# Ordering of the GpSimd key copies in a strided-attention kernel: planner fallback to gate waits, a turn token, and second-half key copies moved to VectorE

A Trainium2 kernel in Tile, reviewed for correctness before it was run.

## The reference

~~~python
import numpy as np
def setup_inputs():
    batch, heads, seq, dim = (8, 12, 1024, 64)
    return {'Q': np.random.randn(batch, heads, seq, dim).astype(np.float32), 'K': np.random.randn(batch, heads, seq, dim).astype(np.float32), 'V': np.random.randn(batch, heads, seq, dim).astype(np.float32), 'stride': 64}
def reference(Q: np.ndarray, K: np.ndarray, V: np.ndarray, stride: int) -> np.ndarray:
    batch, heads, seq, dim = Q.shape
    scale = 1.0 / np.sqrt(dim)
    result = np.zeros_like(V)
    for i in range(seq):
        attend_positions = np.arange(0, seq, stride)
        q = Q[:, :, i:i + 1, :].copy()
        k = K[:, :, attend_positions, :].copy()
        v = V[:, :, attend_positions, :].copy()
        scores = np.einsum('bhqd,bhkd->bhqk', q, k) * scale
        weights = np.exp(scores - np.max(scores, axis=-1, keepdims=True))
        weights = weights / (np.sum(weights, axis=-1, keepdims=True) + 1e-10)
        result[:, :, i, :] = np.einsum('bhqk,bhkd->bhqd', weights, v)[:, :, 0, :]
    return result.astype(np.float32)
import numpy as _np_drawn
_drawn = setup_inputs
def setup_inputs():
    _np_drawn.random.seed(228257001)
    return _drawn()
~~~

## The kernel before

This version failed with a data race:

~~~text
RaceCondition: Serialization hazard (Pool instruction with Q7 core 0 reading SBUF partitions 32-47 then Pool instruction with Q7 core 2 reading SBUF partitions 32-47): the earlier instruction is Pool instruction #15 and engine Pool is only synchronized with Pool instructions through #13 when the current instruction issues; two Q7 cores both reading, or both writing, the same 16 SBUF partitions at the same time can corrupt data and hang the Pool engine (seen on trn2 hardware). Make the Pool engine wait for the earlier instruction's completion before it issues the current one.
Earlier instruction:
I-150 :  PL TensorCopy out=[dt.bfloat16@k_t_92_set+691312:[[7200, 32], [576, 4], [144, 2], [1, 16]]] in=[dt.bfloat16@k_r_93_set+24608:[[768, 32], [64, 4], [1, 2], [2, 16]]] 
Current instruction:
I-154 :  PL TensorCopy wait:S[at_q0]>=16 out=[dt.bfloat16@qb0_76_set:[[2048, 128], [1, 1024]]] in=[dt.float32@qn0_66_set:[[2048, 128], [1, 1024]]]  update:S[gate_cast]++1
~~~

~~~python
import dataclasses
import math
from contextlib import ExitStack
import concourse.bass as bass
import concourse.tile as tile
from concourse import bass_utils, mybir
from concourse._compat import with_exitstack
FP32 = mybir.dt.float32
BF16 = mybir.dt.bfloat16
I16 = mybir.dt.int16
I32 = mybir.dt.int32
AF = mybir.ActivationFunctionType
ALU = mybir.AluOpType
def _ap_with(ap: bass.AP, new_ap, extra_offset: int = 0) -> bass.AP:
    return dataclasses.replace(
        ap, ap=[list(p) for p in new_ap], offset=ap.offset + extra_offset
    )
def _copy(nc, out: bass.AP, in_: bass.AP):
    sides = [
        mybir.BassSymbolicTensorAccessPattern(
            ap=side.ap, dtype=side.dtype, bass_ap=side,
            is_dma=True, for_custom_bir_dma=True,
        )
        for side in (in_, out)
    ]
    return nc.sync.add_instruction(
        mybir.InstDMACopy(
            name=nc.get_next_instruction_name(), engine=mybir.EngineType.SP,
            ins=sides[:1], outs=sides[1:], queue="qSPDynamicHW",
            mode="Copy",
        )
    )
class Program:
    ENGINES = ("PE", "DVE", "ACT", "POOL", "SP")
    def __init__(self, nc, tc):
        self.nc, self.tc, self.ops = nc, tc, []
        self.writer, self.readers = {}, {}
    def op(self, engine, fn, reads=(), writes=(), after=(), lane=None, gate=None, gates=(), looped=False, last=False):
        i = len(self.ops)
        deps, own = set(after), set()
        for k in reads:
            deps.add(self.writer.get(k))
            own.add(self.writer.get(k))
        for k in writes:
            deps.update(self.readers.get(k, ()))
            deps.add(self.writer.get(k))
            own.add(self.writer.get(k))
        deps.discard(None)
        for k in reads:
            self.readers.setdefault(k, []).append(i)
        for k in writes:
            self.writer[k], self.readers[k] = i, []
        self.ops.append(dict(
            engine=engine, fn=fn, lane=lane or engine, deps=deps, own=own,
            gate=gate, gates=gates, last=last, looped=looped or engine == "PE",
        ))
        return i
    def plan(self):
        known = {e: {} for e in self.ENGINES}
        before = {e: {} for e in self.ENGINES}
        signals = set()
        carriers = {}
        for i, o in enumerate(self.ops):
            if o["gate"]:
                carriers.setdefault(o["gate"], []).append(i)
        def learn(e, d):
            for k, v in self.ops[d]["done"].items():
                known[e][k] = max(known[e].get(k, -1), v)
        for i, o in enumerate(self.ops):
            e, waits = o["engine"], []
            for gate, n in o["gates"]:
                assert carriers[gate][n - 1] < i, (i, gate, n)
                learn(e, carriers[gate][n - 1])
            for d in sorted(o["deps"], reverse=True):
                p = self.ops[d]
                if p["lane"] == e and (e == "PE" or d not in o["own"]):
                    continue
                if known[e].get(p["lane"], -1) >= d:
                    continue
                assert not o["looped"], ("needs more gates", i, e, d, p["lane"])
                while self.ops[d]["gate"]:
                    d = next(j for j in range(d + 1, i) if self.ops[j]["lane"] == p["lane"])
                waits.append(d)
                learn(e, d)
            o["waits"] = waits
            signals.update(waits)
            done = dict(known[e])
            if o["lane"] == e:
                for k, v in before[e].items():
                    done[k] = max(done.get(k, -1), v)
                before[e] = done
            done[o["lane"]] = i
            o["done"] = done
        counts = {}
        for i, o in enumerate(self.ops):
            transfer = o["lane"] != o["engine"]
            o["step"] = 16 if transfer else int(i in signals or o["engine"] == "PE" or o["last"])
            if o["gate"]:
                assert not transfer and i not in signals, (i, o)
                o["step"] = 0
            assert o["step"] or o["gate"] or not o["looped"], (i, o)
            if o["step"]:
                counts[o["lane"]] = counts.get(o["lane"], 0) + o["step"]
            o["count"] = counts.get(o["lane"], 0)
        return counts, list(carriers)
    def emit(self, loops):
        nc = self.nc
        engines = {
            "PE": nc.tensor, "DVE": nc.vector, "ACT": nc.scalar,
            "POOL": nc.gpsimd, "SP": nc.sync,
        }
        counts, names = self.plan()
        sems = {lane: self.tc.alloc_semaphore(f"at_{lane}") for lane in counts}
        gates = {name: self.tc.alloc_semaphore(f"gate_{name}") for name in names}
        with self.tc.tile_critical(no_gpsimd_drain=True):
            for e in ("ACT", "DVE", "POOL"):
                engines[e].addr_align(128, max_nops=0)
            for o in self.ops:
                if o["looped"]:
                    continue
                for gate, n in o["gates"]:
                    engines[o["engine"]].wait_ge(gates[gate], n)
                for d in o["waits"]:
                    p = self.ops[d]
                    engines[o["engine"]].wait_ge(sems[p["lane"]], p["count"])
                r = o["fn"]()
                if o["gate"]:
                    r.then_inc(gates[o["gate"]], 1)
                elif o["step"]:
                    r.then_inc(sems[o["lane"]], o["step"])
            nc.sync.wait_ge(sems["POOL"], counts["POOL"])
            for loop in loops:
                loop(sems, gates)
        return [(sems[lane], n) for lane, n in counts.items() if lane.startswith("out")]
@with_exitstack
def kernel_body(
    ctx: ExitStack,
    tc: tile.TileContext,
    Q: bass.AP,
    K: bass.AP,
    V: bass.AP,
    stride: int,
    out: bass.AP,
):
    nc = tc.nc
    B, H, S, D = Q.shape
    NK = S // stride
    scale = 1.0 / math.sqrt(D)
    P = 128
    HG = 4
    NG = B * H // HG
    NC = NG // 2
    SD = S * D
    KW = P + NK
    TURN = 4
    ROUNDS = 8
    assert B * H == NG * HG and S == 1024 and D == 64 and NK == 16 and NG % TURN == NG % ROUNDS == 0
    QBUFS = 10
    OBUFS = 8
    LAST = 1
    sb = ctx.enter_context(tc.tile_pool(name="sb", bufs=1))
    ps = ctx.enter_context(tc.tile_pool(name="ps", bufs=1, space=bass.MemoryType.PSUM))
    edge = sb.tile([P, 32], FP32, name="edge")
    k_raw = sb.tile([P, NC, D], FP32, name="k_raw")
    v_raw = sb.tile([P, NC, D], FP32, name="v_raw")
    k_bf = sb.tile([P, NC, D], BF16, name="k_bf")
    identity = sb.tile([P, P], BF16, name="identity")
    qn = [sb.tile([P, 32 * D], FP32, name=f"qn{i}") for i in range(QBUFS)]
    qb = [sb.tile([P, 32 * D], BF16, name=f"qb{i}") for i in range(2)]
    out_sb = [sb.tile([P, 4, 8, D], FP32, name=f"out_sb{i}") for i in range(OBUFS)]
    qt = [sb.tile([P, 32 * D], BF16, name=f"qt{i}") for i in range(2)]
    rec = [sb.tile([P, 8, 4], FP32, name=f"rec{i}") for i in range(2)]
    w_all = sb.tile([P, 2, 8, P], BF16, name="w_all")
    v_all = sb.tile([P, 4, 4 * D + 4], BF16, name="v_all")
    w_bufs, v_bufs = [w_all[:, i] for i in range(2)], [v_all[:, i] for i in range(4)]
    k_t = sb.tile([P, NG + 1, 2, KW], BF16, name="k_t")
    k_r = sb.tile([P, NC, D], BF16, name="k_r")
    v_bf = sb.tile([P, NC, D], BF16, name="v_bf")
    v_rep = sb.tile([P, NC, 2, D], BF16, name="v_rep")
    perm_v = sb.tile([P, 2, 2, 2, 2, NK], BF16, name="perm_v")
    s_sel = sb.tile([P, 4], BF16, name="s_sel")
    mask = sb.tile([P, 4, D], BF16, name="mask")
    sc_ps = [ps.tile([P, 512], FP32, name=f"sc{i}") for i in range(2)]
    o_ps = [ps.tile([P, 3, 512], FP32, name=f"o{i}") for i in range(2)]
    prog = Program(nc, tc)
    op = prog.op
    stored = {}
    blocks = ((0, 3), (3, 2), (5, 3))
    def load(g):
        n = P if g < 2 else 32
        op("SP", lambda: _copy(
            nc, qn[g % QBUFS],
            _ap_with(Q, [[HG * SD // n, n], [1, HG * SD // n]], g * HG * SD),
        ), writes=[f"qn{g % QBUFS}{h}" for h in range(2)], lane=f"q{g % QBUFS}")
    kv_src = [[stride * D, P], [2 * HG * SD, NC], [1, D]]
    def load_rows(name, tile_, src, lane):
        op("SP", lambda: nc.sync.dma_start(tile_, _ap_with(src, kv_src)),
           writes=[name], lane=lane)
    load_rows("k_raw", k_raw, K, f"out{OBUFS - 2}")
    load(0)
    load_rows("v_raw", v_raw, V, f"out{OBUFS - 1}")
    for g in range(1, QBUFS):
        load(g)
    op("POOL", lambda: nc.gpsimd.memset(identity, 0.0), writes=["identity"])
    op("POOL", lambda: nc.gpsimd.affine_select(
        out=identity, in_=identity, compare_op=ALU.not_equal, fill=1.0, base=0,
        pattern=[[-1, P]], channel_multiplier=1,
    ), reads=["identity"], writes=["identity"])
    id_v = identity.rearrange("p (c b a k) -> p c b a k", c=2, b=2, a=2)
    for c in range(2):
        for a in range(2):
            op("POOL", lambda c=c, a=a: nc.gpsimd.tensor_copy(
                out=perm_v[:, c, a],
                in_=id_v[:, c, :, a].unsqueeze(2).to_broadcast([P, 2, 2, NK]),
            ), reads=["identity"], writes=[f"perm{c}{a}"])
    op("DVE", lambda: nc.vector.memset(k_t, 0.0),
       writes=[f"k_t{m}{c}{s}" for m in range(2) for c in range(2) for s in range(4)],
       gate="scaled")
    op("DVE", lambda: nc.vector.memset(w_all, 0.0),
       writes=[f"w{i}{a}" for i in range(2) for a in range(2)], gate="scaled")
    op("DVE", lambda: nc.vector.tensor_reduce(
        out=s_sel, in_=identity.rearrange("p (h s k) -> p s h k", h=2, s=4),
        op=ALU.max, axis=mybir.AxisListType.XY,
    ), reads=["identity"], writes=["s_sel"])
    op("POOL", lambda: nc.gpsimd.tensor_copy(
        out=v_all[:, :, 4 * D :], in_=s_sel.unsqueeze(1).to_broadcast([P, 4, 4])
    ), reads=["s_sel"], writes=["ones"])
    op("POOL", lambda: nc.gpsimd.tensor_copy(
        out=mask, in_=s_sel.unsqueeze(2).to_broadcast([P, 4, D])
    ), reads=["s_sel"], writes=["mask"])
    halves = (slice(0, 4), slice(4, NC))
    def key_rows(m):
        part = halves[m]
        op("ACT", lambda: nc.scalar.copy(k_bf[:, part], k_raw[:, part]),
           reads=["k_raw"], writes=[f"k_bf{m}"])
        op("DVE", lambda: nc.vector.transpose(
            k_r[:, part].rearrange("p n d -> p (n d)").bitcast(I32),
            k_bf[:, part].rearrange("p n d -> p (n d)").bitcast(I32),
        ), reads=[f"k_bf{m}"], writes=[f"k_r{m}"])
    def keys(m, c, s):
        part = halves[m]
        src, dst, col = 32 * (2 * c + s % 2), 32 * (2 * (s % 2) + s // 2), NK + 32 * s
        e, fn = ("POOL", nc.gpsimd.tensor_copy) if m or s >= 2 else ("ACT", nc.scalar.copy)
        op(e, lambda: fn(
            k_t[dst : dst + 32, 2 * part.start + c : 2 * part.stop : 2, :, col : col + NK],
            k_r[src : src + 32, part].rearrange(
                "p n (a k f) -> p a n f k", a=2, f=2
            )[:, s // 2],
        ), reads=[f"k_r{m}"] + ["mask"] * (e == "POOL"),
           writes=[f"k_t{m}{c}{s}"], gate="copied" if (m, c, s) == (0, 1, 1) else None)
    def value_sums(n):
        rows = o_ps[n][:, 0:2, 0 : NC // 2 * D].rearrange("p c (n d) -> p c n d", d=D)
        for c in range(2):
            r = nc.tensor.matmul(
                rows[:, c], lhsT=perm_v[:, c].rearrange("p a b e k -> p (a b e k)"),
                rhs=v_bf[:, 6 * n : 6 * n + 6], start=True, stop=True,
            )
        return r
    def value_rows(n):
        op("PE", None, reads=["v_bf"] + [f"perm{c}{a}" for c in range(2) for a in range(2)],
           writes=[f"o{n}"], gates=[("masked", 1)], gate="out")
        rows = o_ps[n][:, 0:2, 0 : NC // 2 * D].rearrange("p c (n d) -> p c n d", d=D)
        op("DVE", lambda: nc.vector.tensor_copy(
            out=v_rep[:, 6 * n : 6 * n + 6].rearrange("p n c d -> p c n d"), in_=rows
        ), reads=[f"o{n}"], writes=[f"v_rep{n}"], gates=[("out", n + 1)])
    def values(g):
        v = v_bufs[g % 4]
        op("POOL", lambda: nc.gpsimd.tensor_tensor(
            out=v[:, 0 : 4 * D].rearrange("p (s d) -> p s d", s=4), in0=mask,
            in1=v_rep[:, g // 2, g % 2].unsqueeze(1).to_broadcast([P, 4, D]),
            op=ALU.mult,
        ), reads=["mask", "v_rep0", "v_rep1"], writes=[f"v{g % 4}"], gate="masked")
    half = 16 * D
    def cast(g):
        q, b = qn[g % QBUFS], qb[g % 2]
        op("ACT", lambda: nc.scalar.copy(b[:, half:], q[:, half:]),
           reads=[f"qn{g % QBUFS}1"], writes=[f"qb{g % 2}1"])
        op("POOL", lambda: nc.gpsimd.tensor_copy(out=b[:, 0:half], in_=q[:, 0:half]),
           reads=[f"qn{g % QBUFS}0"] + [f"qb{g % 2}1"] * (g >= 2),
           writes=[f"qb{g % 2}0"], gate="cast")
    def turn_over(g):
        return nc.vector.transpose(qt[g % 2].bitcast(I32), qb[g % 2].bitcast(I32))
    def transpose(g):
        k_in = {0: "00", 1: "01", 8: "10", 9: "11"}.get(g)
        op("DVE", lambda: turn_over(g),
           reads=[f"qb{g % 2}0", f"qb{g % 2}1"] + [f"k_t{k_in}{s}" for s in range(4) if k_in],
           writes=[f"qt{g % 2}"], gate="turned", gates=[("cast", g + 1)], looped=g >= 2)
    def scores(g):
        s = g % 2
        op("PE", None,
           reads=[f"qt{g % 2}"] + [f"k_t{int(min(g, NG - 1) >= 8)}{g % 2}{i}" for i in range(4)],
           writes=[f"sc{s}0", f"sc{s}1"], gates=[("turned", g + 1)])
        if g == NG:
            return
        sc, w = sc_ps[s], w_bufs[g % 2]
        for a in range(2):
            wa = w[64 * a : 64 * a + 64]
            op("ACT", lambda a=a, wa=wa: nc.scalar.activation(
                out=_ap_with(wa, [wa.ap[0], [P, 8], [1, 2], [2, 32]], extra_offset=64 * a),
                in_=sc[64 * a : 64 * a + 64].rearrange("p (t x q) -> p t x q", t=8, x=2),
                func=AF.Exp, bias=0.0, scale=scale,
            ), reads=[f"sc{s}{a}"], writes=[f"w{g % 2}{a}"], gate="raised" if a else None,
               after=[stored[g - OBUFS]] if a and g >= OBUFS else [])
    def parts(g, c):
        i0, n = blocks[c]
        r = rec[g % 2][:, i0 : i0 + n]
        o = o_ps[(3 * g + c) % 2][:, 0:n, 0 : 4 * D].rearrange("p i (s d) -> p i s d", s=4)
        to = out_sb[g % OBUFS][:, :, i0 : i0 + n].rearrange("p s i d -> p i s d")
        return r, o, to, r.unsqueeze(3).to_broadcast([P, n, 4, D])
    def outputs(g, c):
        t = (3 * g + c) % 2
        o_key, to_key = f"o{(3 * g + c) % 2}", f"out{g % OBUFS}{c}"
        op("PE", None, reads=[f"w{g % 2}0", f"w{g % 2}1", f"v{g % 4}", "ones"], writes=[o_key],
           gates=[
               [("raised", g + 1), ("masked", g + 2), ("scaled", 2 * g + 2)],
               [("copied", g + 1)], [("scaled", 2 * g + 3)],
           ][c], gate="out")
        r, o, to, by = parts(g, c)
        r_key = f"rec{g % 2}{c}"
        sums = op("DVE", None, reads=[o_key], writes=[r_key], gates=[("out", 3 * g + c + 3)],
                  gate="own" if c < 2 else None, looped=True)
        if c < 2:
            op("DVE", None, reads=[o_key, r_key], writes=[to_key], gate="scaled",
               gates=[("own", 2 * g + c + 1)], looped=True)
        else:
            op("ACT", lambda: nc.scalar.copy(to, o), reads=[o_key], writes=[to_key, f"copy{g}"],
               after=[sums])
            op("POOL", lambda: nc.gpsimd.tensor_tensor(out=to, in0=to, in1=by, op=ALU.mult),
               reads=[to_key, r_key], writes=[to_key], last=g == NG - 1)
    def send(g):
        o = out_sb[g % OBUFS]
        return _copy(
            nc,
            _ap_with(out, [[16 * D, P], [2 * SD, 2], [1, 16 * D]], g * HG * SD),
            _ap_with(o, [o.ap[0], [1, 1], [1, 32 * D]]),
        )
    def store(g):
        stored[g] = op("SP", lambda: send(g), reads=[f"out{g % OBUFS}{c}" for c in range(3)], lane=f"out{g % OBUFS}")
    key_rows(0)
    key_rows(1)
    for s in range(4):
        keys(0, 0, s)
    cast(0)
    transpose(0)
    for s in range(4):
        keys(0, 1, s)
    scores(0)
    cast(1)
    op("POOL", lambda: nc.gpsimd.tensor_copy(out=v_bf, in_=v_raw), reads=["v_raw"],
       writes=["v_bf"], gate="masked")
    value_rows(0)
    transpose(1)
    value_rows(1)
    values(0)
    values(1)
    cast(2)
    for g in range(NG):
        transpose(g + 2)
        if g + 3 < NG:
            cast(g + 3)
        elif g + 1 < NG:
            op("POOL", lambda: nc.gpsimd.nop(), gate="cast")
        if g + 2 < NG:
            values(g + 2)
        scores(g + 1)
        for c in range(3):
            outputs(g, c)
        if 2 <= g < 6:
            for i in range(2 * g - 4, 2 * g - 2):
                keys(1, i // 4, i % 4)
        if g + 1 < NG:
            op("ACT", lambda: nc.scalar.nop(), reads=[f"copy{g}"], gate="copied")
        if g < NG - LAST:
            store(g)
        if g + QBUFS < NG:
            load(g + QBUFS)
    def dve_stream(sems, gates):
        dve = nc.vector
        with dve.Fori(0, NG // ROUNDS):
            for j in range(ROUNDS):
                dve.wait_ge(gates["cast"], j + 3)
                turn_over(j).then_inc(gates["turned"], 1)
                for c in range(3):
                    r, o, to, by = parts(j, c)
                    dve.wait_ge(gates["out"], 3 * j + c + 3)
                    sums = dve.reciprocal(r, o_ps[(3 * j + c) % 2][:, 0 : blocks[c][1], 4 * D : 4 * D + 4])
                    if c == 2:
                        sums.then_inc(sems["DVE"], 1)
                        continue
                    sums.then_inc(gates["own"], 1)
                    dve.wait_ge(gates["own"], 2 * j + c + 1)
                    dve.tensor_tensor(out=to, in0=o, in1=by, op=ALU.mult).then_inc(gates["scaled"], 1)
            for name, n in (("cast", 1), ("out", 3), ("own", 2)):
                dve.sem_inc(gates[name], -n * ROUNDS)
    def pe_stream(sems, gates):
        pe = nc.tensor
        def score_products(g, k):
            for e in range(2):
                for f in range(2):
                    r = pe.matmul(
                        sc_ps[g % 2], lhsT=k_t[:, k, f, NK * (1 - e) : NK * (1 - e) + P],
                        rhs=_ap_with(
                            qt[g % 2], [qt[g % 2].ap[0], [D, 8], [16 * D, 2], [2, 32]],
                            extra_offset=8 * D * e + f,
                        ),
                        start=e + f == 0, stop=e + f == 2,
                    )
            r.then_inc(sems["PE"], 1)
        pe.wait_ge(gates["turned"], 1)
        score_products(0, 0)
        pe.wait_ge(gates["masked"], 1)
        for n in range(2):
            value_sums(n).then_inc(gates["out"], 1)
        with pe.Fori(0, NG // TURN) as turn:
            for j in range(TURN):
                pe.wait_ge(gates["turned"], j + 2)
                score_products(j + 1, turn * TURN + (j + 1))
                for c, (i0, n) in enumerate(blocks):
                    if c == 0:
                        pe.wait_ge(gates["raised"], j + 1)
                        pe.wait_ge(gates["masked"], j + 2)
                    if c == 1:
                        pe.wait_ge(gates["copied"], j + 1)
                    else:
                        pe.wait_ge(gates["scaled"], 2 * j + 2 + c // 2)
                    for i in range(n):
                        r = pe.matmul(
                            o_ps[(3 * j + c) % 2][:, i, 0 : 4 * D + 4],
                            lhsT=w_bufs[j % 2][:, i0 + i], rhs=v_bufs[j % 4],
                            start=True, stop=True,
                        )
                    r.then_inc(gates["out"], 1)
            for name, n in (("turned", 1), ("raised", 1), ("masked", 1), ("scaled", 2), ("copied", 1)):
                pe.sem_inc(gates[name], -n * TURN)
    pending = prog.emit([dve_stream, pe_stream])
    with tc.tile_critical(sync_engine=mybir.EngineType.DVE, no_gpsimd_drain=True) as landed:
        for sem, n in pending:
            nc.vector.wait_ge(sem, n)
    tc.no_sync_barrier()
    end = send(NG - 1)
    tc.declare_no_dep(end.ins, landed, reason="waits for the older stores alone")
_INS = ['Q', 'K', 'V', 'stride']
_OUTS = [((8, 12, 1024, 64), 'float32')]
_NUMBERS = {'stride': 64}
def kernel(**inputs):
    import numpy as _np
    import concourse.bacc as _bacc
    import concourse.tile as _tile
    from concourse import mybir as _mybir
    from concourse.bass_utils import run_bass_kernel_spmd as _run
    nc = _bacc.Bacc("TRN2", target_bir_lowering=False, num_devices=1)
    arrays, args = {}, []
    for name in _INS:
        if name in _NUMBERS:
            args.append(_NUMBERS[name])
            continue
        a = _np.ascontiguousarray(inputs[name])
        if a.dtype.kind in "iu":
            a = a.astype(_np.int64)
        arrays[f"in_{name}_dram"] = a
        args.append(nc.dram_tensor(f"in_{name}_dram", a.shape, _mybir.dt.from_np(a.dtype), kind="ExternalInput").ap())
    for i, (shape, dtype) in enumerate(_OUTS):
        dt = _mybir.dt.from_np(_np.dtype(dtype))
        args.append(nc.dram_tensor(f"out_{i}_dram", shape, dt, kind="ExternalOutput").ap())
    with _tile.TileContext(nc) as tc:
        kernel_body(tc, *args)
    r = _run(nc, [arrays], core_ids=[0])
    got = tuple(r.results[0][f"out_{i}_dram"] for i in range(len(_OUTS)))
    return got[0]
~~~

## The change

The change removes the overlap between 32-partition Pool key copies and the 128-partition Pool casts that follow them. A "turn" token chains those Pool instructions, and the planner may now wait on a gate semaphore when the awaited operation signals only through its gate. The second-half key copies (`m == 1`) move from Pool inside the main loop to VectorE in the prologue, so only four key copies stay on Pool. Layouts and arithmetic are meant to stay as they were.

~~~diff
--- before.py
+++ after.py
@@ -66,9 +66,9 @@
         def learn(e, d):
             for k, v in self.ops[d]["done"].items():
                 known[e][k] = max(known[e].get(k, -1), v)
         for i, o in enumerate(self.ops):
-            e, waits = o["engine"], []
+            e, waits, gate_waits = o["engine"], [], list(o["gates"])
             for gate, n in o["gates"]:
                 assert carriers[gate][n - 1] < i, (i, gate, n)
                 learn(e, carriers[gate][n - 1])
             for d in sorted(o["deps"], reverse=True):
@@ -77,13 +77,18 @@
                     continue
                 if known[e].get(p["lane"], -1) >= d:
                     continue
                 assert not o["looped"], ("needs more gates", i, e, d, p["lane"])
-                while self.ops[d]["gate"]:
-                    d = next(j for j in range(d + 1, i) if self.ops[j]["lane"] == p["lane"])
-                waits.append(d)
+                while d is not None and self.ops[d]["gate"]:
+                    later = (j for j in range(d + 1, i) if self.ops[j]["lane"] == p["lane"])
+                    d = next(later, None)
+                if d is None:
+                    d = self.ops.index(p)
+                    gate_waits.append((p["gate"], carriers[p["gate"]].index(d) + 1))
+                else:
+                    waits.append(d)
                 learn(e, d)
-            o["waits"] = waits
+            o["waits"], o["gates"] = waits, gate_waits
             signals.update(waits)
             done = dict(known[e])
             if o["lane"] == e:
                 for k, v in before[e].items():
@@ -239,16 +244,19 @@
         ), reads=[f"k_bf{m}"], writes=[f"k_r{m}"])
     def keys(m, c, s):
         part = halves[m]
         src, dst, col = 32 * (2 * c + s % 2), 32 * (2 * (s % 2) + s // 2), NK + 32 * s
-        e, fn = ("POOL", nc.gpsimd.tensor_copy) if m or s >= 2 else ("ACT", nc.scalar.copy)
+        e, fn = (
+            ("DVE", nc.vector.tensor_copy) if m else
+            ("POOL", nc.gpsimd.tensor_copy) if s >= 2 else ("ACT", nc.scalar.copy)
+        )
         op(e, lambda: fn(
             k_t[dst : dst + 32, 2 * part.start + c : 2 * part.stop : 2, :, col : col + NK],
             k_r[src : src + 32, part].rearrange(
                 "p n (a k f) -> p a n f k", a=2, f=2
             )[:, s // 2],
-        ), reads=[f"k_r{m}"] + ["mask"] * (e == "POOL"),
-           writes=[f"k_t{m}{c}{s}"], gate="copied" if (m, c, s) == (0, 1, 1) else None)
+        ), reads=[f"k_r{m}"] + ["mask", "turn"] * (e == "POOL"),
+           writes=[f"k_t{m}{c}{s}"] + ["turn"] * (e == "POOL"), gate="copied" if (m, c, s) == (0, 1, 1) else None)
     def value_sums(n):
         rows = o_ps[n][:, 0:2, 0 : NC // 2 * D].rearrange("p c (n d) -> p c n d", d=D)
         for c in range(2):
             r = nc.tensor.matmul(
@@ -275,14 +283,14 @@
         q, b = qn[g % QBUFS], qb[g % 2]
         op("ACT", lambda: nc.scalar.copy(b[:, half:], q[:, half:]),
            reads=[f"qn{g % QBUFS}1"], writes=[f"qb{g % 2}1"])
         op("POOL", lambda: nc.gpsimd.tensor_copy(out=b[:, 0:half], in_=q[:, 0:half]),
-           reads=[f"qn{g % QBUFS}0"] + [f"qb{g % 2}1"] * (g >= 2),
-           writes=[f"qb{g % 2}0"], gate="cast")
+           reads=[f"qn{g % QBUFS}0"] + [f"qb{g % 2}1"] * (g >= 2) + ["turn"] * (g < 2),
+           writes=[f"qb{g % 2}0"] + ["turn"] * (g < 2), gate="cast")
     def turn_over(g):
         return nc.vector.transpose(qt[g % 2].bitcast(I32), qb[g % 2].bitcast(I32))
     def transpose(g):
-        k_in = {0: "00", 1: "01", 8: "10", 9: "11"}.get(g)
+        k_in = {0: "00", 1: "01"}.get(g)
         op("DVE", lambda: turn_over(g),
            reads=[f"qb{g % 2}0", f"qb{g % 2}1"] + [f"k_t{k_in}{s}" for s in range(4) if k_in],
            writes=[f"qt{g % 2}"], gate="turned", gates=[("cast", g + 1)], looped=g >= 2)
     def scores(g):
@@ -339,12 +347,16 @@
     key_rows(0)
     key_rows(1)
     for s in range(4):
         keys(0, 0, s)
+    for s in range(4):
+        keys(1, 0, s)
     cast(0)
     transpose(0)
     for s in range(4):
         keys(0, 1, s)
+    for s in range(4):
+        keys(1, 1, s)
     scores(0)
     cast(1)
     op("POOL", lambda: nc.gpsimd.tensor_copy(out=v_bf, in_=v_raw), reads=["v_raw"],
        writes=["v_bf"], gate="masked")
@@ -364,11 +376,8 @@
             values(g + 2)
         scores(g + 1)
         for c in range(3):
             outputs(g, c)
-        if 2 <= g < 6:
-            for i in range(2 * g - 4, 2 * g - 2):
-                keys(1, i // 4, i % 4)
         if g + 1 < NG:
             op("ACT", lambda: nc.scalar.nop(), reads=[f"copy{g}"], gate="copied")
         if g < NG - LAST:
             store(g)
~~~

## The check

The check is the build for the chip, then a run in the instruction-level simulator with its race detector on. The run must end, and the outputs must be finite and agree with the reference within bounds. The ways it can end:

A. it passes
B. a data race: two accesses to the same memory (SBUF, PSUM or DRAM) that nothing orders, a PSUM bank conflict among them
C. a semaphore race: a wait that different increments can meet, or an increment or clear that is not ordered with a wait and can change what the wait sees
D. deadlock or hang: instructions wait on each other for ever, whether the build finds the cycle, the simulator stops, or the run times out
E. NaN or inf turns up in an output or on the way
F. wrong values: finite, but they differ from the reference by more than the check allows
G. a read of memory that was never written or still holds another tile's data, or an access out of bounds
H. the build refuses the kernel: no space, an operand or instruction that the hardware rules do not allow, or a check of the builder such as low-precision accumulation
I. the chip stops the program with an error

## The review, before the run

**Pool serialization (the reported race).** The Trainium skill's GPSIMD Engine Reference says consecutive Pool instructions do not synchronise the eight cores.
- The Pool order is now mask copy, keys(0,0,2), keys(0,0,3), cast(0), keys(0,1,2), keys(0,1,3), cast(1).
- keys(0,0,2) waits for `mask`. Each later one has the previous "turn" writer in `own`, so the same-lane skip does not apply.
- After cast(1), every Pool instruction spans 128 partitions from 0, so each core keeps its own 16. Closed.

**New gate fallback.** keys(0,1,2) depends on cast(0), which carries gate `cast`.
- No Pool operation lies between them, so `d` becomes None and the wait is `("cast", 1)`.
- Only cast(0) has incremented the gate by then.
- DVE's `sem_inc(gates[name], -n * ROUNDS)` follows its wait for cast(1), which Pool issues after this wait. The decrement is ordered.
- No other new dependency reaches the fallback.

**Second-half keys on DVE.**
- keys(1,0,0) waits on its own `k_r1` transpose. That also covers the earlier `k_t` memset, and the other copies inherit it.
- PE learns of them through `turned`: keys(1,0,*) precede transpose(0), and keys(1,1,*) precede transpose(1).
- The slice `8+c : 24 : 2` gives 8 entries, matching `k_r[:, 4:12]`. There is one input tensor, so the two-input quadrant hang does not arise.

**Gate counts.**
- `cast`: 24 casts plus 2 nops make 26; DVE waits up to 26.
- `masked`: 1 + 24 = 25; PE's last wait is 25.
- `scaled`: 2 memsets plus 2 per group; waits are 2g+2 and 2g+3.
- `copied`: keys(0,1,1) plus 23 nops make 24; 24 are needed.
- The Pool nops have no wait on cast(23). That is a small semaphore doubt.

**PSUM reuse.** The `o` pair is freed through `scaled` (c = 0, 2) and `copied` (c = 1). `sc` is freed through the ACT exp chain. No new overlap found.

**Layout.** Scores close: the keys' `dst` quadrant 2*(s%2)+s//2 matches the Q head's quadrant, and the `e` shift of 16 columns matches `8 * D * e`. Two later copies do not close.

First, `value_rows` reads `rows` as [P, c=2, n=6, d]. It writes `v_rep[:, 6 * n : 6 * n + 6].rearrange("p n c d -> p n c d")`, which is [P, 6, 2, d].
- That rearrange changes nothing, and an instruction walks both patterns in order.
- Block (n=0, c=1) of `v_rep` is destination block 1. It receives source block 1, which is (c=0, n=1).
- `values(1)` reads `v_rep[:, 0, 1]`, so group 1 gets group 2's V rows.

Second, `parts` has `o` as [P, n, 4, D], from "p i (s d) -> p i s d", and `by` in the same order. But `to` is `.rearrange("p s i d -> p s i d")`, which is [P, 4, n, D].
- `send` needs `out_sb[p, S, t, d]`: flat offset S*512 + t*64 + d, row 16*(p%64) + 8*(S%2) + t.
- For block c=0 (n=3), source (i=0, S=1) is block 1 and lands at (S=0, i=1). The row 8 places into the chunk is stored as row 1.
- Source (i=0, S=3) lands at (S=1, i=0), which belongs to another head pair.
- The ACT copy and Pool multiply for c=2 use the same `to`, so they agree with each other but keep the wrong placement.

Element counts match (768, and 256n per partition). The earlier version emitted these same lines and reached the simulator, so the builder evidently accepts them. Every destination element is still written, so nothing is NaN or unwritten. The result is finite and permuted across rows and heads, far beyond bf16 error. The diff touches neither line, and the earlier run stopped before any output was compared.

**Least trust:** the identity rearranges in `parts` and `value_rows`.

Chances: A 20, B 5, C 4, D 2, E 1, F 61, G 2, H 4, I 1.

Forecast: F.

## The result

The version failed with a semaphore race.

~~~text
SemaphoreRace: Pool (I-564) increments semaphore 123:gate_cast from 8 to 9 and is not ordered after DVE (I-662)'s wait for it >= 8, which can be met by Pool (I-550) (incremented it to 8) and also by this update: on hardware the wait may pass after either.
~~~

## The repair

A later version passed the same check. Against the failing version:

~~~diff
--- before.py
+++ after.py
@@ -371,7 +371,7 @@
         if g + 3 < NG:
             cast(g + 3)
         elif g + 1 < NG:
-            op("POOL", lambda: nc.gpsimd.nop(), gate="cast")
+            op("POOL", lambda: nc.gpsimd.nop(), reads=[f"out{(g - 1) % OBUFS}2"], gate="cast")
         if g + 2 < NG:
             values(g + 2)
         scores(g + 1)
~~~

## Why

**The lines.** The gate `cast` is a plain counter. It is raised 24 times by the Pool copies in `cast(g)` and twice by a filler for the last two groups:

`op("POOL", lambda: nc.gpsimd.nop(), gate="cast")`

The filler has no `reads`, `writes` or `after`. Its `deps` set is therefore empty, and `plan` emits no wait before it.

**Counting the message.** `NG` is 24 and `dve_stream` runs 24 // 8 = 3 trips. Each trip ends by subtracting 8 from `cast`. In the last trip the counter stands 16 below the raw number of increments.
- At j = 5 of that trip (group 21) the wait is `j + 3` = 8, which is raw increment 24. That is cast(23), emitted at g = 20.
- Raw increment 25 is the filler at g = 21. It moves the counter from 8 to 9.

The same figures also fit cast(8) in trip one and cast(16) in trip two, and the message does not name the opcode. The repair decides between them: it changes only the fillers, and the check then passes. So I-564 is taken to be the filler at g = 21 and I-550 to be cast(23).

**Why the filler and not a cast.** A real cast is no better ordered against DVE's next wait. cast(g+3) and the filler of iteration g both follow the Pool multiply of group g-1. That multiply follows DVE's last reciprocal of group g-1, which comes before the wait in question. The difference is the kind of instruction. Casts run on one engine in queue order, so their increments come in order. The Trainium skill's PSUM page says a nop runs on the sequencer, which waits only until earlier instructions are dispatched, not until they complete. The filler's increment may therefore land before cast(23)'s. The count of 8 can then be reached by either one, as the message says.

**The repair.** It adds `reads=[f"out{(g - 1) % OBUFS}2"]`. At g = 21 the key is `out42`, last written by the Pool multiply of group 20, block 2. That writer is on the same lane but stands in `own`, so the test `d not in o["own"]` does not skip it. Pool waits on its own completion semaphore for the multiply. In iteration 20, Pool's order is cast(23), values(22), then the multiply. Once the multiply has completed, cast(23) has completed and signalled.

This is a cure. It forces cast(23)'s increment to come first, and it does so without ordering the filler after DVE's wait.

**Unrelated lines.** The planner fallback, the `turn` token and the move of the second-half keys to VectorE play no part. The filler line is unchanged by the diff and was already in the earlier version. That run stopped near Pool instruction #15, before it could matter.

**Not settled.** The checker's exact rule is not printed; the distinction between casts and nops is inferred from the skill page and from what went unreported. The run does not show whether the second filler (g = 22) needs its new read. Its program order already puts it behind the multiply of group 21, which follows the j = 5 wait.

## On a chip

It could do harm: an early filler increment would let DVE run `turn_over(5)` on `qb[1]` before cast(23) had finished, which could give wrong Q values for group 23. This rests on the Trainium skill's PSUM page, which says a nop's increment can fire while earlier engine work is in flight; no chip run is shown.

## The review in hindsight

The review touched the faulty spot: "The Pool nops have no wait on cast(23). That is a small semaphore doubt." It gave C only 4 and did not pursue the point. Under **Gate counts** it added up 26 increments against a wait of 26. That total is right, but it says nothing about the order in which the increments arrive, and the order was not checked for an instruction that does not pass through the engine.

The code shows the gap by contrast. The ACT filler reads `op("ACT", lambda: nc.scalar.nop(), reads=[f"copy{g}"], gate="copied")`, so ACT waits for its own copy to complete before signalling. The Pool filler has no such read.

The forecast of F rested on "That rearrange changes nothing, and an instruction walks both patterns in order" and on the matching claim about `to`. The later version passed with both places untouched, so the predicted permutation of rows and heads did not happen. The printed code shows the wrong step: `value_rows` uses `.rearrange("p n c d -> p c n d")` and `parts` uses `.rearrange("p s i d -> p i s d")`. Neither is an identity; each puts the destination's dimensions in the order of its source. The review misquoted both strings, so nothing shown supported 61 for F.

The review's closing of the Pool race and its trace of the gate fallback agree with the later pass.

## What to carry to other kernels

When a counting semaphore is raised by both engine instructions and nops, matching totals are not enough: ask whether the nop's increment can land before the previous engine instruction's. Check that such a nop comes behind a wait for the completion of the last real producer, or of a later instruction of the same in-order compute engine, or behind an explicit drain of that engine, or that it is ordered after the wait it could meet. When a change removes an early stop, review the unchanged lines that the earlier run never reached, above all the tail cases of a loop.
